# A change to a kernel

A Trainium2 kernel in raw Bass. Each change is traced through the code before it is run; then its result is given, and at the end why.

## The inputs

From the reference program:

~~~python
D_MODEL = 1024
BATCH = 1
SEQ = 512
DEPTH = 1
MEM_LEN = 256
RET_HEADS = 4
RET_HEAD_DIM = 128
RET_WIDTH = RET_HEADS * RET_HEAD_DIM
DIFF_HEADS = 4
DIFF_HALF_DIM = 64
DIFF_V_DIM = 2 * DIFF_HALF_DIM
DIFF_WIDTH = DIFF_HEADS * DIFF_V_DIM
MIX_WIDTH = RET_WIDTH + DIFF_WIDTH
IN_COLS = 4 * RET_WIDTH + 3 * DIFF_WIDTH
MEM_HEADS = 4
MEM_HEAD_DIM = D_MODEL // MEM_HEADS
D_FF = 2816
CHUNK = 128
Q_BLOCK = 128
EPS = 1e-6
NEG_BIG = -1e30
NEG_INF = -1e30
BIG = 1e30
NSA_HEADS = 16
NSA_GROUPS = 4
NSA_HPG = NSA_HEADS // NSA_GROUPS
NSA_DH = 64
NSA_SCALE = NSA_DH ** -0.5
CMP_BLOCK = 32
CMP_STRIDE = 16
CMP_HIDDEN = 128
SEL_BLOCK = 64
SEL_TOPK = 16
N_LOCAL_FORCED = 2
WINDOW = 512
SEL_QBLOCK = 32
WIN_QBLOCK = 128
ML_HEADS = 4
ML_DH = 128
ML_CHUNK = 64
CONV_WIDTH = 4
MEM_DH = 128
MEM_SCALE = MEM_DH ** -0.5
D_FF_2 = -(-8 * D_MODEL // (3 * 256)) * 256
N_BRANCH = 3
NSA_Q = NSA_HEADS * NSA_DH
NSA_KV = NSA_GROUPS * NSA_DH
ML_W = ML_HEADS * ML_DH
def setup_inputs(seed=0):
    out = dict(first_inputs(seed))
    for name, value in second_inputs(seed + 1).items():
        if name != "x":
            out[name + "_2"] = value
    return out
def setup_inputs(seed=0):
    import zlib
    import numpy as np
    out = dict(_drawn_inputs(seed))
    spreads = {}
    factors = {'norm_ffn1': 3.304,
     'ret_norm': 5.545,
     'diff_q_norm': 4.184,
     'diff_k_norm': 4.155,
     'diff_norm': 3.497,
     'norm_mem_q': 8.0,
     'norm_mem_kv': 8.0,
     'mem_q_norm': 8.0,
     'mem_k_norm': 8.0,
     'norm_ffn2': 6.054,
     'cmp_pe_k_2': 64.0,
     'ml_conv_b_2': 28.545,
     'g_mem_2': 5.377,
     'cmp_w1_k_2': 5.018,
     'cmp_w2_k_2': 5.064,
     'cmp_pe_v_2': 8.0,
     'ml_head_g_2': 8.0}
    for name, (base, spread) in spreads.items():
        noise = np.random.default_rng([zlib.crc32(name.encode()), seed]).standard_normal(out[name].shape)
        drawn = base * np.exp(spread * noise) if base else spread * noise
        out[name] = __import__('jax').numpy.asarray(drawn.astype(out[name].dtype))
    for name, factor in factors.items():
        out[name] = (out[name] * factor).astype(out[name].dtype)
    return out
~~~

## The kernel

This version passes the check below. Parts that the changes do not touch are left out, as marked.

~~~python
from contextlib import ExitStack, contextmanager
import numpy as np
import concourse.bass as bass
from concourse import mybir
F32 = mybir.dt.float32
F32R = mybir.dt.float32r
ACT = mybir.ActivationFunctionType
ALU = mybir.AluOpType
AX = mybir.AxisListType
P = 128
D = 1024
T = 512
M = 256
KD = D // P
TT = T // P
# ... lines 16 to 21 left out
CMP_L, CMP_S, CMP_N = 32, 16, 31
# ... lines 23 to 37 left out
NPAR = C_PE + CMP_L
K_ID, K_ONE, K_BLK = 0, 128, 256
# ... lines 40 to 46 left out
NORM = dict(stats=1, free3=1, rcp=1, roots=1, spreads=1, h32s=KD, hhis=KD, hlos=KD)
# ... lines 48 to 50 left out
RESCALE = dict(stats=1, free3=1, rcp=1, roots=1, spreads=1, xs=KD, squares=KD, taken=KD - 1)
# ... lines 52 to 57 left out
ADD_Z = dict(stats=1, free3=1, rcp=1, roots=1, spreads=1, dve=KD, xs=KD, squares=KD, taken=KD - 1)
ADD_Z_LAST = dict(stats=1, free3=1, rcp=1, roots=1, spreads=1, dve=KD, xs=KD)
MEM_NORM = dict(stats=1, free3=1, rcp=1, rinv=1, mems=1)
MIX = dict(products=36, splits=36, highs=36, free0=8, free1=8, free2=7, free3=2, free4=25, free5=25, free6=17, free7=9,
           strips=4, decays=4, scores=48, stats=17, spreads=16, sqs=16, rcp=16, rinv=16, normed=16, negmax=16, exps=32,
           dve=71, probs=16, turned=16, outs=8, gated=3, cats=4, hhis=KD, hlos=KD, plows=3, xs=8, squares=KD, sums=KD - 1,
# ... lines 64 to 66 left out
KV1 = dict(products=16, pieces=2, free0=2, free1=2, free2=2, free3=2, free4=1, free5=1, free6=1, free7=1, sqs=1, rcp=1, rinv=1,
           turned=1, dve=2)
MEMA = dict(products=16, splits=16, highs=16, free0=4, free1=4, free2=4, free4=4, free5=4, free6=8, free7=4, stats=4,
            spreads=4, sqs=4, rcp=4, rinv=4, normed=4, scores=8, negmax=8, dve=20, probs=8, turned=8, outs=8, hhis=KD,
            hlos=KD, plows=3, xs=8, squares=KD, sums=KD - 1, cleared=1)
CMP = dict(products=4, splits=4, highs=4, free0=2, free1=2, dve=2, acts=2, stats=2, free3=2, turned=2, free6=2)
STEPS = 16 * GROUPS
QUARTERS = STEPS // 4
NSA = dict(products=16, splits=16, highs=16, free0=7, free1=7, free2=9, free3=STEPS, free4=STEPS + GROUPS,
           free5=STEPS + GROUPS, free6=STEPS, free7=5, twins=GROUPS, cscores=2 * GROUPS, cmps=GROUPS, cexps=GROUPS,
           cprobs=GROUPS, cturned=GROUPS, scores=2 * STEPS, exps=2 * STEPS, probs=2 * STEPS, turned=2 * STEPS, outs=8,
# ... lines 78 to 82 left out
GATES = dict(outs=1, free7=1, gates=1, acts=5, free2=1, dve=4, stats=2, free3=2, turned=1, free6=1)
SPREAD = dict(scores=8, free4=4, free5=4)
ML = dict(products=4, splits=4, highs=4, free0=2, free1=1, free2=1, heads=1, dve=15, convs=2, exps=4, scores=4, free4=2,
          free5=2, outs=1, turned=1, free6=1, free7=1, sqs=1, stats=1, free3=1, rcp=1, rinv=1, cats=1)
KV2 = dict(products=8, free0=1, free1=1, free4=1, free5=1)
MEM2 = dict(products=4, splits=4, highs=4, free0=2, free1=2, scores=8, free4=4, free5=4, negmax=8, dve=16, probs=8,
            turned=8, free6=8, outs=4, free7=4)
# ... lines 90 to 108 left out
    def at(self, name, more=0):
        value = self.base.get(name, 0) + more
        if self.turn is not None and self.events.get(name, 0):
            value = self.turn * self.events[name] + value
        return value
# ... lines 114 to 126 left out
def build(nc, xT, memT, mem2T, par, con, tab, headtab, w8, w7, w4, gatew, cmpw1, cmpw2, outT):
    with ExitStack() as ctx:
# ... lines 129 to 134 left out
        bank = [ctx.enter_context(nc.psum_tensor(f"bank{b}", [P, 512], F32)) for b in range(8)]
# ... lines 136 to 169 left out
        w1c = big[:, :].rearrange("p (l h) -> p l h", l=CMP_L)
# ... lines 171 to 177 left out
        kvc = hid[:, 8:13, :]
# ... lines 179 to 185 left out
        rows = hid[:, 18:22, :]
# ... lines 187 to 199 left out
        ident, ones, blocks64 = consts[:, K_ID:K_ID + P], consts[:, K_ONE:K_ONE + P], consts[:, K_BLK:K_BLK + P]
# ... lines 201 to 228 left out
        products = sem("panel_products")
        stats = sem("sums_over_partitions")
        scores = sem("scores_made")
        turned = sem("probs_turned")
# ... lines 233 to 266 left out
        splits = sem("panels_split")
# ... lines 268 to 271 left out
        def _(sp):
# ... lines 273 to 371 left out
            done = TOTAL["xs"] - KD
            for k in range(KD):
                sp.wait_ge(xs, done + k + 1)
# ... lines 375 to 377 left out
        def _(pool):
            n = Counts()
            pool.memset(nought, 0.0)
            def clear_sum(stat):
                pool.wait_ge(stats, n.at("stats", stat))
# ... lines 383 to 402 left out
            def split_turns(turns, events, panels, last=None, between=None):
                with n.turns(pool, turns, events) as i:
                    for nth, j in enumerate(panels):
                        split(nth, j, "act" if last is None else last[nth] if nth < 2 else panels[nth - 2] + 1)
                        if nth == 1 and between is not None:
                            between(i)
# ... lines 409 to 474 left out
            pool.wait_ge(stats, n.at("stats"))
# ... lines 476 to 495 left out
        def _(pe):
# ... lines 497 to 509 left out
            def h_panel(nth, out, stationary_tokens=False, ready=None, between=None, moving=(hhi, hlo),
                        kt=KD, start=True, stop=True):
                high, low = (parts[nth % 2][:, c, :, :] for c in range(2))
                mhi, mlo = moving
                pe.wait_ge(splits, n.at("splits", nth + 1))
                if stationary_tokens:
                    for t in range(TT):
                        tokens = slice(t * P, (t + 1) * P)
                        if t >= 1 and between is not None:
                            between(t)
                        for k in range(KD):
                            pe.matmul(out(t), mhi[:, k, tokens], high[:, k, :], start=(k == 0), stop=False)
                            pe.matmul(out(t), mhi[:, k, tokens], low[:, k, :], start=False, stop=False)
                            mm = pe.matmul(out(t), mlo[:, k, tokens], high[:, k, :], start=False, stop=(k == KD - 1))
                else:
                    for k in range(kt):
                        if ready is not None:
                            pe.wait_ge(hhis, ready - kt + k + 1)
                        pe.matmul(out, high[:, k, :], mhi[:, k, :], start=(start and k == 0), stop=False)
                        pe.matmul(out, low[:, k, :], mhi[:, k, :], start=False, stop=False)
                    if between is not None:
                        between()
                    for k in range(kt):
                        if ready is not None:
                            pe.wait_ge(hlos, ready - kt + k + 1)
                        mm = pe.matmul(out, high[:, k, :], mlo[:, k, :], start=False, stop=(stop and k == kt - 1))
                mm.then_inc(products, 1)
            def emptied(b, more=0):
                pe.wait_ge(free[b], n.at(f"free{b}", more))
            def stat(k, matrix, *sources):
# ... lines 540 to 544 left out
                mm.then_inc(stats, 1)
# ... lines 546 to 548 left out
            def norm_columns():
# ... lines 550 to 558 left out
                mm.then_inc(stats, 1)
            def tile_columns(k, freed=0):
# ... lines 561 to 566 left out
                mm.then_inc(taken if k < KD - 1 else stats, 1)
# ... lines 568 to 572 left out
            def norm_spread():
                pe.wait_ge(roots, n.at("roots", 1))
                for t in range(TT):
                    mm = pe.transpose(bank[3][:, t * P:(t + 1) * P], root_ms[:, t:t + 1].to_broadcast([P, P]), ident)
# ... lines 577 to 580 left out
            def ffn(memory=False):
# ... lines 582 to 584 left out
                with n.turns(pe, KF // 2, FFN_UP):
                    for u in range(2):
                        emptied(0, u)
                        h_panel(2 * u, bank[0][:, :], ready=h_done if u == 0 else None)
                        emptied(1, u)
                        h_panel(2 * u + 1, bank[1][:, :])
# ... lines 591 to 593 left out
                for c, k in enumerate(CHUNKS):
                    for m in range(KD):
                        if c == 0:
                            emptied(m)
                        h_panel(c * KD + m, bank[m][:, :], ready=None if m else n.at("hlos", sum(CHUNKS[:c + 1])),
                                moving=stores[c % 2], kt=k, start=(c == 0), stop=(c == len(CHUNKS) - 1))
                n.past(FFN_DOWN)
            def out_product(events):
                for m in range(KD):
# ... lines 603 to 608 left out
                    h_panel(m, bank[m % 2][:, :], ready=None if m else n.at("hlos", KD))
# ... lines 610 to 616 left out
            def turn_probs(k, tile, source, p):
                pe.wait_ge(probs, n.at("probs", p))
                emptied(6, k)
                for b in range(tile):
                    mm = pe.transpose(bank[6][:, b * P:(b + 1) * P], source[:, b * P:(b + 1) * P], ident)
                mm.then_inc(turned, 1)
# ... lines 623 to 661 left out
            for h in range(HEADS):
                for c in range(2):
                    for t in range(MT):
                        mm = pe.transpose(bank[h][:, c * M + t * P:c * M + (t + 1) * P],
                                          km[:, 2 * (h // 2) + t, (2 * (h % 2) + c) * P:(2 * (h % 2) + c + 1) * P], ident)
            mm.then_inc(turned, 1)
# ... lines 668 to 671 left out
            def values(p, banks, ready=None):
                q, (high, low) = p % 4, (parts[p % 2][:, c, :, :] for c in range(2))
                pe.wait_ge(splits, n.at("splits", p + 1))
                for t in range(TT):
                    tokens = slice(t * P, (t + 1) * P)
# ... lines 677 to 685 left out
                for t in range(TT):
                    tokens = slice(t * P, (t + 1) * P)
# ... lines 688 to 708 left out
            def column_sums(v, matrix=ones[:, 0:1]):
# ... lines 710 to 716 left out
                mm.then_inc(stats, 1)
            def spread(v, w=1):
                pe.wait_ge(rinvs, n.at("rinv", v + 1))
                for t in range(TT):
                    r = rinv[:, t * P:(t + 1) * P] if w == 2 else root_ms[:, t:t + 1].to_broadcast([P, P])
                    mm = pe.transpose(bank[3][:, t * P:(t + 1) * P], r, ident)
# ... lines 723 to 739 left out
            def paired_scores(i, row):
                if row == 0:
                    pe.wait_ge(normed, n.at("normed", NORM_K[i] + 1))
                for m in range(2):
                    half = slice(64 * m, 64 * m + 64)
                    emptied(4 + m, 1 + 6 * i + row)
                    pe.matmul(bank[4 + m][:, 0:(row + 1) * P], qs[half, 0, row * P:(row + 1) * P],
                              ks[half, 0, 0:(row + 1) * P], start=True, stop=True).then_inc(scores, 1)
            def turn_row(i, row):
                pe.wait_ge(probs, n.at("probs", 4 * i + row + 1))
                emptied(6, 1 + 4 * i + row)
                for b in range(row + 1):
                    mm = pe.transpose(bank[6][:, b * P:(b + 1) * P], o_sb[:, row % 2, b * P:(b + 1) * P], ident)
                mm.then_inc(turned, 1)
# ... lines 754 to 766 left out
            pe.matmul(bank[3][:, 0:2], ones[0:64, :], lprod[0:64, :], start=True, stop=True).then_inc(stats, 1)
# ... lines 768 to 904 left out
            def query_sums(h):
# ... lines 906 to 911 left out
                mm.then_inc(stats, 1)
# ... lines 913 to 921 left out
            def turn_pair(h, pair):
                pe.wait_ge(probs, n.at("probs", 2 * h + pair + 1))
                emptied(6, 2 * h + pair)
                for j in range(MT):
                    for s in range(2):
                        mm = pe.transpose(bank[6][:, j * M + s * P:j * M + (s + 1) * P],
                                          exm[2 * pair + s][:, j * P:(j + 1) * P], ident)
                mm.then_inc(turned, 1)
# ... lines 930 to 966 left out
            query(1, 0, 24)
            for h in range(HEADS - 1):
                a, b = 2 * h + 2, 2 * h + 3
                query(a, 0, 3)
                query_sums(h)
                query(a, 3, 9)
                spread(h)
                query(a, 9, 15)
                memory_scores(h, 0)
                query(a, 15, 19)
                memory_scores(h, 1)
                query(a, 19, 24)
                query(b, 0, 6)
                turn_pair(h, 0)
                query(b, 6, 14)
                turn_pair(h, 1)
                query(b, 14, 20)
                memory_out(h, 0)
                memory_out(h, 1)
                query(b, 20, 24)
            h = HEADS - 1
            query_sums(h)
            finished(8, 0, 3)
            spread(h)
            finished(8, 3, 6)
            memory_scores(h, 0)
            finished(9, 0, 2)
            memory_scores(h, 1)
            finished(9, 2, 5)
            turn_pair(h, 0)
            finished(9, 5, 6)
            finished(8, 0, 6, True)
            turn_pair(h, 1)
            finished(9, 0, 6, True)
            memory_out(h, 0)
            memory_out(h, 1)
            last_pair(8)
            last_pair(9)
            for p in range(10, 16):
                query(p, 0, 24)
            n.past(MEMA)
            norm()
            n.past(NORM)
            ffn(True)
            def second_keys(h, a=0, b=KD):
                if a == 0:
                    pe.wait_ge(loaded[h], 16 * n.at(f"loads{h}", 1))
                    if h == 0:
                        pe.wait_ge(mems, n.at("mems"))
                    if h % 2 == 0:
                        emptied(h // 2)
                for k in range(a, b):
                    mm = pe.matmul(bank[h // 2][:, h % 2 * M:(h % 2 + 1) * M], slot[h][:, k, :], memh[:, k, :],
                                   start=(k == 0), stop=(k == KD - 1))
                if b == KD:
                    mm.then_inc(products, 1)
            def second_values(q):
                pe.wait_ge(loaded[q], 16 * n.at(f"loads{q}", 2))
                for t in range(MT):
                    if q == 0:
                        emptied(4 + t)
                    out = bank[4 + t][:, :].rearrange("p (h c) -> p h c", h=HEADS)
                    for j in range(2):
                        mm = pe.matmul(out, memh[:, 2 * q + j, t * P:(t + 1) * P], slot[q][:, j::2, :],
                                       start=(q == 0 and j == 0), stop=(q == 3 and j == 1))
                mm.then_inc(products, 1)
            second_keys(0)
            norm_columns()
            second_keys(1)
            norm_spread()
            for k in range(KD):
                second_keys(2 + k // 4, 2 * (k % 4), 2 * (k % 4) + 2)
                tile_columns(k, RESCALE["free3"])
            second_values(0)
            n.past(RESCALE)
            norm_spread()
            n.past(NORM)
            for q in range(1, 4):
                second_values(q)
            n.past(KV2)
# ... lines 1047 to 1068 stand in the diff
                mm = pe.matmul(bank[3][0:4, t * P:T], lf[:, 1, t, :], tables[:, K_CUM:K_CUM + T - t * P],
                               start=(t == 0), stop=(t == TT - 1))
            mm.then_inc(stats, 1)
            emptied(6)
            for t in range(TT):
                pe.matmul(bank[6][0:4, t * P:T], lf[:, 2, t, :], tables[:, K_CUM:K_CUM + T - t * P],
                          start=(t == 0), stop=False)
            for t in range(TT):
# ... lines 1077 to 1102 stand in the diff
            for g in range(GROUPS):
                mm = pe.matmul(bank[6][:, 64 * g:64 * (g + 1)], hidv[:, g, :, :].rearrange("p a b -> p (a b)"),
                               w2[:, P:P + 64], start=True, stop=True)
            mm.then_inc(turned, 1)
            n.past(CMP)
            def sparse_panel(c, a, b):
                p, out = c if c < 3 else c + 4, bank[c % 2][:, :]
                high, low = (parts[p % 2][:, part, :, :] for part in range(2))
                if a == 0:
                    pe.wait_ge(splits, n.at("splits", p + 1))
                    emptied(c % 2, earlier(c))
                for m in range(a, b):
                    k = m // 2 if m < 16 else m - 16
                    mm = pe.matmul(out, (low if m < 16 and m % 2 else high)[:, k, :], (hhi if m < 16 else hlo)[:, k, :],
                                   start=(m == 0), stop=(m == 23))
                if b == 24:
                    mm.then_inc(products, 1)
            def sparse_values(q, a, b):
                high, low = (parts[(3 + q) % 2][:, part, :, :] for part in range(2))
                if a == 0:
                    pe.wait_ge(splits, n.at("splits", 3 + q + 1))
                for m in range(a, b):
                    t, j = (m // 4, m // 2 % 2) if m < 16 else ((m - 16) // 2, m % 2)
                    at = (0, 1, 2, 7)[t]
                    if q == 0 and m < 16 and m % 4 == 0:
                        emptied(at, (2, 1, 0, 0)[t])
                    out = bank[at][:, :].rearrange("p (h c) -> p h c", h=GROUPS)
                    mm = pe.matmul(out, (hhi if m < 16 else hlo)[:, 2 * q + j, t * P:(t + 1) * P],
                                   (low if m < 16 and m % 2 else high)[:, j::2, :],
                                   start=(q == 0 and m < 16 and m % 4 == 0), stop=(q == 3 and m >= 16 and j == 1))
                if b == 24:
                    mm.then_inc(products, 1)
            def woven(first, count, piece):
                while count:
                    p, a = divmod(first, 24)
                    b = min(24, a + count)
                    piece(p, a, b)
                    first, count = first + b - a, count - (b - a)
            def compressed_scores(g):
                for odd in range(2):
                    emptied((3 * g + odd) % 2, earlier(3 * g + odd) + 1)
                    emptied(4 + odd, 17 * g)
                if g == 0:
                    emptied(3)
                for t in range(TT):
                    for pair in range(2):
                        for odd in range(2):
                            half, at = slice(64 * odd, 64 * odd + 64), (2 * t + pair) * 32
                            mm = pe.matmul(bank[4 + odd][:, at:at + CMP_N], q_of[g][half, pair, t * P:(t + 1) * P],
                                           kc_of[half, g, :], start=True, stop=True)
                            if t == TT - 1 and pair == 1:
                                mm.then_inc(cscores, 1)
            def turn_compressed(g):
                pe.wait_ge(cprobs, n.at("cprobs", g + 1))
                emptied(2, 1 + 2 * g)
                for t in range(TT):
                    mm = pe.transpose(bank[2][:, t * P:(t + 1) * P], ssum[:, t * P:(t + 1) * P], ident)
                mm.then_inc(cturned, 1)
            def sparse_scores(s):
                g, pair, br, row = s // 16, s // 8 % 2, s // 4 % 2, s % 4
                if s % 16 == 0:
                    pe.wait_ge(twins, 32 * n.at("twins", g + 1))
                for odd in range(2):
                    half = slice(64 * odd, 64 * odd + 64)
                    emptied(4 + odd, 17 * g + 1 + s % 16)
                    pe.matmul(bank[4 + odd][:, 0:(row + 1) * P], q_of[g][half, pair, row * P:(row + 1) * P],
                              k_of[g][half, br, 0:(row + 1) * P], start=True, stop=True).then_inc(scores, 1)
            def turn_sparse(s):
                pe.wait_ge(probs, n.at("probs", 2 * s + 2))
                for odd in range(2):
                    emptied((6, 3)[odd], s)
                    for b in range(s % 4 + 1):
                        mm = pe.transpose(bank[(6, 3)[odd]][:, b * P:(b + 1) * P],
                                          exs[(2 * s + odd) % 4][:, b * P:(b + 1) * P], ident)
                    mm.then_inc(turned, 1)
            def sparse_out(c):
                g, pair, br = c // 4, c // 2 % 2, c % 2
                out = bank[(7, 2)[pair]]
                emptied(6, 4 * c + 4)
                emptied(3, 4 * c + 4)
# ... lines 1183 to 1224 left out
            for s in range(8):
                scores_of(s, [ident[0:4, s % 4:s % 4 + 1].to_broadcast([4, P])],
                          [rows[0:4, 1 if s < 4 else 3, :]], T)
# ... lines 1228 to 1231 left out
            def mlstm_turn(tails):
                emptied(0)
                h_panel(0, bank[0][:, :])
                emptied(1)
                h_panel(1, bank[1][:, :], between=tails[0])
                emptied(2)
                h_panel(2, lambda t: bank[2][:, t * P:(t + 1) * P], True)
                emptied(0, 1)
                h_panel(3, bank[0][:, :])
# ... lines 1241 to 1256 left out
                mm.then_inc(turned, 1)
# ... lines 1258 to 1313 left out
            with n.turns(pe, KD, MERGE):
                for j, (k0, kt) in enumerate(((0, 8), (8, 4), (12, 4))):
                    emptied(0, j)
                    h_panel(j, bank[0][:, :])
# ... lines 1318 to 1329 left out
        def _(act):
# ... lines 1331 to 1349 left out
            def column_root():
# ... lines 1351 to 1353 left out
                copy(rinv[:, :], bank[3][:, :], 3)
            def head_square(k, half, source, read):
                act.wait_ge(stats, n.at("stats", read))
                act.activation(sqh[:, half, 0:source.shape[1]], source, ACT.Square).then_inc(sqs, 1)
            def copy(out, source, b, scale=1.0):
                act.activation(out, source, ACT.Copy, scale=scale).then_inc(free[b], 1)
# ... lines 1360 to 1379 left out
            def z_square(k):
                act.wait_ge(products, n.at("products", k + 1))
                square(k, k % 2, bank[k % 2][:, :])
                copy(hid[:, k, :], bank[k % 2][:, :], k % 2)
# ... lines 1384 to 1414 left out
            def z_square_down(m):
                act.wait_ge(products, n.at("products", DOWN - KD + m + 1))
                square(m, m % 2, bank[m][:, :])
                copy(big8[:, m, :], bank[m][:, :], m)
# ... lines 1419 to 1456 left out
            def place_turned(k, i, blocks):
                act.wait_ge(turned, n.at("turned", k + 1))
                copy(PT[:, 0:blocks, i * P:(i + 1) * P],
# ... lines 1460 to 1478 left out
            for f in range(2):
                for t in range(MT):
                    b, at = 2 * f + t, 4 * f + 2 * t
                    act.activation(km[:, b, 0:M], bank[b][:, 0:M], ACT.Copy, scale=root_ms[:, at:at + 1])
                    copy(km[:, b, M:2 * M], bank[b][:, M:2 * M], b, root_ms[:, at + 1:at + 2])
            act.wait_ge(turned, n.at("turned", 1))
            for h in range(HEADS):
                copy(km[:, h, :], bank[h][:, :], h)
            act.wait_ge(products, n.at("products", 16))
            for f in range(2):
                for t in range(MT):
                    copy(vm[:, t, f * 512:(f + 1) * 512], bank[4 + 2 * f + t][:, :], 4 + 2 * f + t)
            n.past(KV1)
            def head_squares(v, b, out, gain):
                if v >= 2:
                    act.wait_ge(stats, n.at("stats", v))
                act.activation(sqh[:, v % 2, :], bank[b][:, :], ACT.Square).then_inc(sqs, 1)
                copy(out, bank[b][:, :], b, gain)
# ... lines 1497 to 1503 left out
            def row_exponentials(i, row):
                act.wait_ge(negmaxs, n.at("negmax", 4 * i + row + 1))
                for m in range(2):
                    a, width = 2 * (row % 2) + m, (row + 1) * P
# ... lines 1508 to 1523 left out
            act.wait_ge(stats, n.at("stats", 1))
            act.activation(le, bank[3][:, 0:2], ACT.Exp).then_inc(free[3], 1)
            act.wait_ge(products, n.at("products", 8))
            for t in range(TT):
                copy(vd[:, t, :], bank[4 + t][:, :], 4 + t)
            for i in range(HEADS):
                q, k, rq, rk, rg = range(8 + 5 * i, 13 + 5 * i)
                if i >= 1:
                    act.wait_ge(products, n.at("products", rg - 5 + 1))
                    act.wait_ge(cats, n.at("cats", i - 1))
                    copy(silu[:, 0, :], bank[(rg - 5 - 8) % 3][:, :], (rg - 5 - 8) % 3)
# ... lines 1535 to 1555 left out
                copy(qs[:, 1, :], bank[(rq - 8) % 3][:, :], (rq - 8) % 3)
# ... lines 1557 to 1563 left out
                copy(ks[:, 1, :], bank[(rk - 8) % 3][:, :], (rk - 8) % 3)
# ... lines 1565 to 1582 left out
            act.wait_ge(outs, n.at("outs", 2 * i + 2))
            head_squares(NORM_R[i], 7, hid[:, i, :], params[:, C_RET:C_RET + 1])
            head_root(NORM_R[i])
            act.wait_ge(normed, n.at("normed", NORM_D[i] + 1))
            high_tile(7)
            act.wait_ge(cats, n.at("cats", HEADS))
            high_tile(3)
            for p in range(30, 36):
                high_part(p, p % RING, p - 1, load=1 + p // RING)
                x_square(p - 30)
            for k in range(KD - 2, KD):
                x_square(k)
            n.past(MIX)
            norm()
            def query_tiles(h):
                for c in range(2):
                    p = 2 * h + c
                    act.wait_ge(products, n.at("products", p + 1))
                    if c == 0 and h >= 1:
                        act.wait_ge(stats, n.at("stats", h))
                    made = act.activation(sqh[:, c, :], bank[c][:, :], ACT.Square)
                    if c == 1:
                        made.then_inc(sqs, 1)
                    copy((qs, ks)[h % 2][:, c, :], bank[c][:, :], c, gqk[:, c:c + 1])
                    dense_high(p + 2, 2)
                head_root(h)
            def memory_exponentials(h, pair):
                act.wait_ge(negmaxs, n.at("negmax", 2 * h + pair + 1))
                for s in range(2):
                    a = 2 * pair + s
                    made = act.activation(exm[a][:, 0:M], bank[4 + pair][:, s * M:(s + 1) * M], ACT.Exp,
                                          bias=negmax4[:, a:a + 1], accum_out=esum[:, a:a + 1])
                made.then_inc(free[4 + pair], 1)
            def place_pair(h, pair):
                act.wait_ge(turned, n.at("turned", 2 * h + pair + 1))
                copy(PT[:, 2 * (h % 2):2 * (h % 2) + 2, pair * M:(pair + 1) * M],
                     bank[6][:, :].rearrange("p (j n) -> p j n", j=MT), 6)
            for h in range(HEADS):
                query_tiles(h)
                if h == HEADS - 1:
                    for k in range(3):
                        high_tile(k)
                if h >= 1:
                    for c in range(2):
                        act.wait_ge(outs, n.at("outs", 2 * h - 1 + c))
                        copy(hid[:, 2 * h - 2 + c, :], bank[(7, 2)[c]][:, :], (7, 2)[c])
                if h == HEADS - 1:
                    for k in range(3, 6):
                        b = (7, 2)[k % 2]
                        act.wait_ge(free[b], n.at(f"free{b}", k // 2 + 1))
                        high_tile(k)
                memory_exponentials(h, 0)
                memory_exponentials(h, 1)
                place_pair(h, 0)
                place_pair(h, 1)
            for c in range(2):
                act.wait_ge(outs, n.at("outs", 7 + c))
                act.activation(hhi[:, 6 + c, :], bank[(7, 2)[c]][:, :], ACT.Copy).then_inc(hhis, 1)
            act.dma_start(memh[:, :, :], mem2T).then_inc(mem_loaded, 16)
            for p in range(10, 16):
                high_part(p, p % RING, p - 1, load=1 + p // RING)
                x_square(p - 10)
            for k in range(KD - 2, KD):
                x_square(k)
            n.past(MEMA)
            norm(ffn=True)
            ffn_of_memory(2)
            act.wait_ge(products, n.at("products"))
            act.dma_start(w1c[:, :, :], cmpw1).then_inc(cmp_loaded, 16)
            column_root()
            for k in range(KD):
                act.wait_ge(xs, n.at("xs", k + 1))
                tile_square(k, x[:, k, :])
            n.past(RESCALE)
            norm()
            act.wait_ge(products, n.at("products", 8))
            for b in range(2):
                copy(k2[:, 2 * b:2 * b + 2, :], bank[b][:, :].rearrange("p (h m) -> p h m", h=2), b)
            for t in range(MT):
                copy(v2[:, t, :], bank[4 + t][:, :], 4 + t)
# ... lines 1663 to 1668 stand in the diff
            act.wait_ge(free[2], n.at("free2", 1))
            act.activation(lf[:, 3, :, :], ifp[:, :, 4:8], ACT.Abs).then_inc(acts, 1)
            act.wait_ge(acts, 2)
# ... lines 1672 to 1682 stand in the diff
            for g in (2, 3):
                place_group(g)
            all_n, bias_at = GROUPS * CMP_N, GROUPS * CMP_N
            act.wait_ge(stats, n.at("stats", 1))
            act.activation(pebias[:, 0:1], bank[3][:, bias_at:bias_at + 1], ACT.Copy).then_inc(acts, 1)
            act.wait_ge(acts, n.at("acts", 1))
            act.activation(hidk, bank[3][:, 0:all_n], ACT.Silu, bias=pebias[:, 0:1]).then_inc(free[3], 1)
            act.wait_ge(turned, n.at("turned", 1))
            act.activation(pebias[:, 1:2], bank[6][:, bias_at:bias_at + 1], ACT.Copy).then_inc(acts, 1)
            act.wait_ge(acts, n.at("acts", 2))
            act.wait_ge(dves, n.at("dve", 2))
            for a in range(4):
                mm = act.activation(hidv[:, :, a, 0:CMP_N], bank[6][:, 0:all_n].rearrange("p (g b) -> p g b", g=GROUPS),
                                    ACT.Silu, bias=pebias[:, 1:2])
            mm.then_inc(free[6], 1)
            act.wait_ge(stats, n.at("stats", 2))
            copy(kc_all, bank[3][:, 0:all_n], 3)
            n.past(CMP)
            def query_or_key(c):
                g, p = c // 3, c if c < 3 else c + 4
                act.wait_ge(products, n.at("products", p + 1))
                if c % 3 < 2:
                    copy(q_of[g][:, c % 3, :], bank[c % 2][:, :], c % 2, 64 ** -0.5)
                    return
                k, b = k_of[g], c % 2
                act.activation(k[0:64, 0, :], bank[b][0:64, :], ACT.Copy, scale=-1.0)
                copy(k[64:P, 1, :], bank[b][64:P, :], b, -1.0)
                act.wait_ge(free[b], n.at(f"free{b}", earlier(c) + 1))
                act.dma_start(k[64:P, 0, :], k[0:64, 0, :]).then_inc(twins, 16)
                act.dma_start(k[0:64, 1, :], k[64:P, 1, :]).then_inc(twins, 16)
            def place_sparse(s):
                row = s % 4
                for odd in range(2):
                    act.wait_ge(turned, n.at("turned", 2 * s + odd + 1))
                    b = (6, 3)[odd]
                    copy(PTs[odd][:, 0:row + 1, row * P:(row + 1) * P],
                         bank[b][:, 0:(row + 1) * P].rearrange("p (a b) -> p a b", a=row + 1), b)
            def sparse_exponentials(s):
                for odd in range(2):
                    b, k, width = 4 + odd, (2 * s + odd) % 4, (s % 4 + 1) * P
                    act.wait_ge(free[b], n.at(f"free{b}", s // 16 * 17 + 1 + s % 16 + 1))
                    act.activation(exs[k][:, 0:width], scs[k][:, 0:width], ACT.Exp, bias=least[:, k:k + 1], scale=-1.0,
                                   accum_out=esum[:, k:k + 1]).then_inc(exps, 1)
            for c in range(3):
                query_or_key(c)
            panels_made = 3 * 24
            for s in range(STEPS + 3):
                g, p = s // 16, s % 16
                if s == 5:
                    act.wait_ge(products, n.at("products", 7))
                    for t, b in enumerate((0, 1, 2, 7)):
                        copy(v_sparse[:, t, :], bank[b][:, :], b)
                if p == 5 and s < STEPS:
                    act.wait_ge(cturned, n.at("cturned", g + 1))
                    copy(PTc, bank[2][:, :], 2)
                if 2 <= s < STEPS + 2:
                    place_sparse(s - 2)
                if s < STEPS:
                    sparse_exponentials(s)
                if s < STEPS and p == 0:
                    act.wait_ge(cmps, n.at("cmps", g + 1))
                    act.activation(e16, c16, ACT.Exp).then_inc(cexps, 1)
                if s >= 10 and s % 8 == 3 or s == STEPS + 2:
                    c = (s - 8) // 8
                    act.wait_ge(outs, n.at("outs", c + 1))
                    copy(hid[:, c, :], bank[(7, 2)[c % 2]][:, :], (7, 2)[c % 2])
                fill = V_FILL[p] if g == 0 and p < len(V_FILL) else FILL[p] if 0 < g < GROUPS - 1 and p < len(FILL) else (0, 0)
                if s >= 5:
                    for c in range(panels_made // 24, (panels_made + sum(fill)) // 24):
                        query_or_key(c)
                    panels_made += sum(fill)
            n.past(NSA)
            for s in range(8):
                act.wait_ge(scores, n.at("scores", s + 1))
                copy((negM if s < 4 else emb)[:, s % 4, :], bank[4 + s % 2][:, :], 4 + s % 2,
                     -1.0 if s < 4 else 1.0)
            n.past(SPREAD)
            act.wait_ge(pads, 1)
            with n.turns(act, HEADS, ML):
                for c in range(2):
                    act.wait_ge(products, n.at("products", c + 1))
                    copy(xp[:, c, 3:T + 3], bank[c][:, :], c)
# ... lines 1765 to 1768 left out
                copy(vs[:, :], bank[2][:, :], 2)
# ... lines 1770 to 1775 left out
                act.wait_ge(turned, n.at("turned", 1))
# ... lines 1777 to 1780 left out
            def second_query_tile(p):
                act.wait_ge(products, n.at("products", p + 1))
                copy(qs[:, p % 2, :], bank[p % 2][:, :], p % 2, P ** -0.5)
            second_query_tile(0)
            def second_out(h):
                act.wait_ge(outs, n.at("outs", h + 1))
                copy(hid[:, 12 + h, :], bank[7][:, :], 7)
# ... lines 1788 to 1823 left out
        def _(dve):
            n = Counts()
            means = [0]
            def reciprocal_mean(k, r, scale, eps, width=T):
                dve.wait_ge(stats, n.at("stats", k + 1))
# ... lines 1829 to 1843 left out
            def column_mean():
                dve.wait_ge(stats, n.at("stats", 1))
# ... lines 1846 to 1861 left out
            def ffn_up():
                done = 0
                for turns, early in EARLY:
                    with n.turns(dve, turns, FFN_UP) as i:
                        for u in range(2):
                            dve.wait_ge(free[0], n.at("free0", u + 1))
                            dve.wait_ge(products, n.at("products", 2 * u + 2))
                            dve.tensor_tensor(tile(hid, i * 2 + (2 * done + u)), silu[:, u, :], bank[1][:, :],
                                              ALU.mult).then_inc(free[1], 1)
                    done += turns
# ... lines 1872 to 1942 left out
            done = [0]
            def step(instruction):
                instruction.then_inc(dves, 1)
                done[0] += 1
                return done[0]
            def inverse_mean(v, scale, eps, w=1):
                dve.wait_ge(stats, n.at("stats", 1 + v + 1))
# ... lines 1950 to 1960 left out
            def row_scores(i, row):
                width = (row + 1) * P
                for m in range(2):
                    a = 2 * (row % 2) + m
                    dve.wait_ge(scores, n.at("scores", 12 * i + 2 * row + m + 1))
                    dve.tensor_tensor_reduce(scm[a][:, 0:width], bank[4 + m][:, 0:width], strip[:, T - width:T], 1.0, -3e38,
                                             ALU.add, ALU.max, maxs4[:, a:a + 1]).then_inc(free[4 + m], 1)
                for m in range(2):
                    dve.wait_ge(free[4 + m], n.at(f"free{4 + m}", 1 + 6 * i + row + 1))
                at = slice(2 * (row % 2), 2 * (row % 2) + 2)
                dve.tensor_scalar(negmax4[:, at], maxs4[:, at], -1.0, None, ALU.mult).then_inc(negmaxs, 1)
            def row_difference(i, row):
                width, a = (row + 1) * P, 2 * (row % 2)
                r0, r1 = rsm[:, a:a + 1], rsm[:, a + 1:a + 2]
                e0, e1 = exm[a][:, 0:width], exm[a + 1][:, 0:width]
                dve.wait_ge(exps, n.at("exps", 8 * i + 2 * row + 2))
# ... lines 1977 to 1981 left out
                if 4 * i + row >= 2:
                    dve.wait_ge(turned, n.at("turned", 4 * i + row - 1))
                dve.scalar_tensor_tensor(o_sb[:, row % 2, 0:width], e1, r1, e0, ALU.mult, ALU.add).then_inc(probs, 1)
# ... lines 1985 to 2060 left out
            assert done[0] == MIX["dve"], done
            n.past(MIX)
            norm(G_MEMQ)
            done[0] = 0
            def memory_maxima(h, pair):
                at = slice(2 * pair, 2 * pair + 2)
# ... lines 2067 to 2071 left out
            def memory_probs(h, pair):
                at = slice(2 * pair, 2 * pair + 2)
# ... lines 2074 to 2079 left out
            for h in range(HEADS):
                dve.wait_ge(stats, n.at("stats", h + 1))
# ... lines 2082 to 2105 left out
            assert done[0] == MEMA["dve"], done
# ... lines 2107 to 2128 left out
            dve.wait_ge(turned, n.at("turned", 1))
            dve.tensor_copy(rows[0:4, 0, :], bank[6][0:4, :]).then_inc(free[6], 1)
            dve.wait_ge(free[6], n.at("free6", 1))
            dve.tensor_tensor_scan(rows[0:4, 1, :], rows[0:4, 0, :], rows[0:4, 0, :], 0.0, ALU.max,
                                   ALU.max).then_inc(dves, 1)
            dve.wait_ge(dves, n.at("dve", 4))
            dve.wait_ge(stats, n.at("stats", 1))
            dve.tensor_tensor(rows[0:4, 2, :], bank[3][0:4, :], rows[0:4, 1, :], ALU.add).then_inc(free[3], 1)
            dve.wait_ge(stats, n.at("stats", 2))
# ... lines 2138 to 2140 left out
            dve.tensor_copy(kvc[:, GROUPS, 0:CMP_L], params[:, C_PE:C_PE + CMP_L]).then_inc(dves, 1)
# ... lines 2142 to 2144 left out
            dve.wait_ge(turned, n.at("turned", 2))
            for a in range(4):
                rows_a, at = slice(32 * a, 32 * a + 32), a // 2 * P + 64 * (a % 2)
# ... lines 2148 to 2151 left out
            done[0] = 0
# ... lines 2153 to 2188 left out
            def sparse_probs(s):
                g, pair, br, row, a = s // 16, s // 8 % 2, s // 4 % 2, s % 4, 2 * s % 4
# ... lines 2191 to 2193 left out
                for odd in range(2):
                    e, gate = exs[a + odd][:, 0:(row + 1) * P], 12 * g + 3 * (2 * pair + odd) + 1 + br
                    dve.tensor_scalar(e, e, rsm[:, a + odd:a + odd + 1], gates[:, row, gate:gate + 1], ALU.mult,
# ... lines 2197 to 2207 left out
            assert done[0] == NSA["dve"], done
            n.past(NSA)
            n.past(SPREAD)
            dve.wait_ge(turned, n.at("turned"))
# ... lines 2212 to 2251 left out
            done[0] = 0
# ... lines 2253 to 2289 left out
TOTAL = {"xs": 1 + 2 * KD + 3 * KD}
# ... lines 2291 to 2294 left out
def _tables():
# ... lines 2296 to 2305 left out
    for t in range(TT):
        ok = (np.arange(CMP_N)[None, :] * CMP_S + CMP_L - 1) <= (t * P + r)[:, None]
# ... lines 2308 to 2318 left out
def kernel(**inputs):
# ... lines 2320 to 2323 left out
    I = {k: _np.asarray(v) for k, v in inputs.items()}
    def W(name):
        return I[name][0]
    def cols(start, width=P):
        return slice(start, start + width)
# ... lines 2329 to 2414 left out
~~~

## The check

Each version is built for the chip and then run in the instruction-level simulator with its race detector on. The run must end, and the outputs must be finite and agree with the reference within bounds. A version can fail by a data race, a semaphore race, a deadlock, NaN or inf, wrong values, a read of memory that it has not written, or a refusal by the build. The simulator fills memory that was never written with NaN and refuses most reads of bytes that still belong to an earlier tile.

## Change 1, to the kernel above

~~~diff
--- before.py
+++ after.py
@@ -1047,22 +1047,30 @@
             def group_product(g):
                 emptied(g % 2, g // 2)
                 h_panel(g, bank[g % 2][:, :], ready=None if g else n.at("hlos"))
+            def gate_columns():
+                emptied(6, 1)
+                emptied(3, 1)
+                for t in range(TT):
+                    mm = pe.matmul(bank[3][:, 4 * t:4 * t + 4], rows[0:4, 0, t * P:(t + 1) * P], ident[0:4, 0:4],
+                                   start=True, stop=True)
+                mm.then_inc(stats, 1)
             pe.wait_ge(tables_loaded, 16)
             pe.wait_ge(params_loaded, 16)
             pe.wait_ge(cmp_loaded, 48)
+            group_product(0)
             pe.wait_ge(h32s, n.at("h32s"))
             emptied(7)
             for k in range(KD):
                 mm = pe.matmul(bank[7][0:GATE_COLS, :], gate_w[:, k, :], h32[:, k, :], start=(k == 0), stop=(k == KD - 1))
             mm.then_inc(outs, 1)
-            group_product(0)
+            group_product(1)
             emptied(7, 1)
             emptied(2)
             for t in range(TT):
                 mm = pe.matmul(bank[2][:, t * GATE_COLS:(t + 1) * GATE_COLS], gate_rows[:, t * P:(t + 1) * P],
                                ident[0:GATE_COLS, 0:GATE_COLS], start=True, stop=True)
             mm.then_inc(gates_made, 1)
-            group_product(1)
+            group_product(2)
             pe.wait_ge(dves, n.at("dve", 3))
             emptied(3)
             for t in range(TT):
@@ -1077,26 +1085,22 @@
                 mm = pe.matmul(bank[6][0:4, t * P:(t + 1) * P], ifp[:, t, 0:4], ident, start=False,
                                stop=(t == TT - 1))
             mm.then_inc(turned, 1)
-            group_product(2)
-            emptied(6, 1)
-            emptied(3, 1)
-            for t in range(TT):
-                mm = pe.matmul(bank[3][:, 4 * t:4 * t + 4], rows[0:4, 0, t * P:(t + 1) * P], ident[0:4, 0:4],
-                               start=True, stop=True)
-            mm.then_inc(stats, 1)
+            emptied(1, 1)
+            h_panel(3, bank[1][:, :], between=gate_columns)
             n.past(GATES)
-            group_product(3)
             emptied(0, 2)
             emptied(1, 2)
             pe.wait_ge(dves, n.at("dve", 1))
             width = (GROUPS + 1) * CMP_N
-            for row, b, done in ((slice(0, 64), 3, stats), (slice(64, P), 6, turned)):
-                emptied(b)
-                for l in range(CMP_L):
+            emptied(3)
+            emptied(6)
+            for l in range(CMP_L):
+                for row, b, done in ((slice(0, 64), 3, stats), (slice(64, P), 6, turned)):
                     mm = pe.matmul(bank[b][:, 0:width].rearrange("p (g b) -> p g b", b=CMP_N), w1c[row, l, :],
                                    kvc[row, :, l:l + CMP_S * (CMP_N - 1) + 1:CMP_S],
                                    start=(l == 0), stop=(l == CMP_L - 1))
-                mm.then_inc(done, 1)
+                    if l == CMP_L - 1:
+                        mm.then_inc(done, 1)
             emptied(3, 1)
             pe.matmul(bank[3][:, 0:GROUPS * CMP_N], w2[:, 0:P], hidk, start=True, stop=True).then_inc(stats, 1)
             emptied(6, 1)
@@ -1663,6 +1667,11 @@
             n.past(KV2)
             act.wait_ge(outs, n.at("outs", 1))
             copy(gate_rows, bank[7][0:GATE_COLS, :], 7)
+            def place_group(g):
+                act.wait_ge(products, n.at("products", g + 1))
+                copy(kvc[:, g, :], bank[g % 2][:, :], g % 2)
+            place_group(0)
+            place_group(1)
             act.wait_ge(gates_made, 1)
             g4 = bank[2][:, 0:TT * GATE_COLS].rearrange("p (t c) -> p t c", t=TT)
             act.activation(gates[:, :, :], g4[:, :, 0:48], ACT.Sigmoid).then_inc(acts, 1)
@@ -1672,11 +1681,6 @@
             act.activation(lf[:, 3, :, :], lf[:, 3, :, :], ACT.Exp, scale=-1.0).then_inc(acts, 1)
             act.wait_ge(acts, 3)
             act.activation(lf[:, 3, :, :], lf[:, 3, :, :], ACT.Ln, bias=1.0).then_inc(acts, 1)
-            def place_group(g):
-                act.wait_ge(products, n.at("products", g + 1))
-                copy(kvc[:, g, :], bank[g % 2][:, :], g % 2)
-            for g in (0, 1):
-                place_group(g)
             act.wait_ge(free[3], n.at("free3", 1))
             act.activation(rows[0:4, 3, :], rows[0:4, 2, :], ACT.Exp, scale=-1.0).then_inc(acts, 1)
             n.past(GATES)
~~~

### Trace

1. Hunks in order.
- PE, hunk 1: defines `gate_columns` (waits on free6 and free3, four matmuls `rows[0:4, 0]` -> bank 3, one `stats` increment). `group_product(0)` moves ahead of the `h32s` wait and the bank 7 gate matmuls. `group_product(1)` moves ahead of the bank 2 matmuls, and `group_product(2)` ahead of the `dves` wait and bank 3.
- PE, hunk 2: the old `group_product(2)`, inline gate columns and `group_product(3)` become `emptied(1, 1)` plus `h_panel(3, bank[1], between=gate_columns)`, before `n.past(GATES)`. The compression loops swap: `l` outer, banks 3 and 6 inner, both `emptied` calls first, the increment on the last `l`.
- ACT: `place_group(0)` and `(1)` move ahead of `wait_ge(gates_made, 1)`. They write `kvc[:, 0:2]`, read banks 0 and 1, and increment free0 and free1.

2. Do the counts in `n` survive moving panel 3 before `n.past(GATES)`? `GATES = dict(outs=1, free7=1, gates=1, acts=5, free2=1, dve=4, stats=2, free3=2, turned=1, free6=1)` has no `splits`, `products`, `free0`, `free1` or `hlos`. So `n.at("splits", 4)` and `n.at("free1", 1)` have the same value on either side of it. `emptied(0, 2)` and `emptied(1, 2)` after it still match `CMP` with free0=2, free1=2. Panel 3 uses `parts[1]` and bank 1, as `group_product(3)` did. No count shifts.

3. `between()` is called without arguments in the non-token branch of `h_panel`, and `gate_columns()` takes none. It runs once, after 16 high matmuls and before the 8 low ones. Its `emptied(6, 1)` and `emptied(3, 1)` are evaluated before `n.past(GATES)`, so they mean the first GATES event on each bank, as before.

4. Does the insert disturb the open group in bank 1? `gate_columns` writes only bank 3, columns 0:16. By the Trainium skill's PSUM page, `first_mm` clears the bits of one bank's quadrants only, so the bits of bank 1 stay set and the low matmuls accumulate. Within bank 3 each of the four matmuls is a complete start/stop write on disjoint columns, so a later clear loses no sum.

5. Bank handover for the groups. g=0: `emptied(0, 0)` waits for free0 through KV2, whose free0 and free1 come from the ACT copies of banks 0 and 1 into `k2`. g=1: `emptied(1, 0)`, likewise. g=2: `emptied(0, 1)` needs one copy, `place_group(0)`. g=3: `emptied(1, 1)` needs `place_group(1)`. The overwritten data has been read in each case.

6. Could PE and ACT wait on each other? PE order: product 1, gate matmul (outs), product 2, `emptied(7, 1)`, gates_made, `emptied(0, 1)`, product 3. ACT order: outs 1, copy `gate_rows` (free7), products 1, free0, products 2, free1, gates_made. Product 2 is issued before PE's wait on free7, and free7 needs only outs. ACT reaches free0 before gates_made, while PE needs free0 only after issuing gates_made. There is no cycle.

7. The later chain: PE waits for dve 3, writes bank 3 (stats 1) and bank 6 (turned 1), then does the high half of panel 3, then waits for free6 1 and free3 1. DVE gives free6 after `wait_ge(turned, n.at("turned", 1))`, and free3 after stats 1 and its own scan. Neither printed wait needs product 4. ACT's `wait_ge(free[3], n.at("free3", 1))` is met by the same DVE instruction. ACT then reaches `place_group(2)` and `(3)`, and products 3 and 4 follow without another ACT event.

8. New dependency: stats 2 of GATES now comes after split 4. Would the splitter wait for that stats before split 4? Pool's split code in this phase is left out, as are the DVE lines before `turned`. A printed `pool.wait_ge(stats, n.at("stats"))` stands close to the end of Pool's block, without its surrounding base; it cannot be placed in this phase from the printed lines. Panel 3 uses `parts[1]`, whose previous user is panel 1, already finished. The ACT stream printed between KV2 and `n.past(CMP)` makes no high part, so ACT's move starves no split. The risk stays unproved.

9. Does anything lose its order when `group_product(0)` precedes the `h32s` wait? It reads `parts[0]`, `hhi` and `hlo`. `ready=n.at("hlos")` waits per k for both `hhis` and `hlos`: for k=0 at base-7, for k=7 at the full base. The gate matmuls still follow `pe.wait_ge(h32s, ...)`. Panels 1 to 3 pass `ready=None`, after panel 0 has waited for all eight.

10. Who could still use `kvc[:, 0:2]` (hid tiles 8 and 9) when ACT writes them earlier? ACT waits for outs 1 and for products, so every earlier PE read is over, the gate matmuls over `gate_w` and `h32` included. `rows = hid[:, 18:22, :]` is disjoint from `hid[:, 8:13, :]`. The bank 2 matmuls read `gate_rows`, whose definition is left out, as are those of `lf` and `ifp`; no printed line puts them inside tiles 8 and 9. Reads of the FFN's `hid` preceded KV2's products.

11. Bank 2: its matmuls follow `emptied(7, 1)`, which orders the ACT write of `gate_rows`, and `emptied(2)`. The ACT Sigmoid waits for gates_made. The new ACT copies between touch banks 0 and 1 while PE may be writing bank 2, so no bank is shared. While ACT copies bank 0, PE may write bank 1; it comes back to bank 0 only through `emptied(0, 1)`.

12. Compression loop by hand. l=0: rows 0:64 -> bank 3 with start, rows 64:128 -> bank 6 with start. l=15: both without start or stop. l=31: bank 3 with stop and `stats` +1, then bank 6 with stop and `turned` +1. Each bank receives the same 32 products in the same l order, over 155 columns. The adjacent row tiles differ; the skill forbids two row tiles in one bank at once, but these use two banks. Both handovers come first: `emptied(3)` needs both GATES free3 events, `emptied(6)` the one free6. The DVE addition and the `tensor_copy` of bank 6 are therefore finished.

13. Does hoisting `emptied(6)` above the bank 3 matmuls make a cycle? Its event is the `rows` copy by DVE, already demanded by `gate_columns`. `emptied(3)` needs DVE's second bank 3 read, which waits for stats 2 from `gate_columns`, issued earlier. It closes.

14. Reads in that loop: `kvc` groups 0 to 3 are covered by `emptied(0, 2)` and `emptied(1, 2)`, i.e. `place_group(2)` and `(3)`, with ACT being in order. Group 4 comes from DVE's copy of `params`, covered by `wait_ge(dves, n.at("dve", 1))`. `w1c` is covered by `cmp_loaded` 48, still ahead of everything.

15. Semaphore increments: `stats`, `turned`, `products` and `outs` in this stretch all come from PE, whose matmuls complete in program order by the skill. The sequence on `stats` remains cumulative sum, gate columns, keys hidden layer, then `kc`. ACT's and DVE's values 1 and 2 name the same events as before. `acts` keeps its order, since `place_group` does not increment it.

16. The printed code shows no fault. The riskiest new accesses are `place_group(0)` writing `kvc` before the gates are finished, closed by `act.wait_ge(outs, n.at("outs", 1))` and the products wait, and bank 3 being written inside panel 3, closed by `emptied(3, 1)`. What remains is a hidden wait on Pool or an alias in the left-out definitions. The forecast is a pass.

Verdict before the run: it passes the check (chance of passing: 86 in 100).

### Result

The version passed the check. It also gave the right result on a Trainium2 chip.

## Why change 1 passed

A near version failed with a data race:

~~~text
PsumBankConflict: PSUM bank conflict (core 0): PE WRITE(bank1) and the earlier Activation READ(bank1) both use PSUM bank 1, partitions 0-31, and nothing orders them: the earlier instruction is Activation instruction #631 and engine PE is only synchronized with Activation instructions through #630.
Prior Instruction I-10450 : ACT Activation wait:S[panel_products]>=230 out=[dt.float32@hid_set+4608:[[11264, 128], [1, 512]]] in=[dt.float32@bank1_set:[[512, 128], [1, 512]], 0, 1, 0] func=ActivationFunctionType.Copy  update:S[bank1_free]++1
[cut]
~~~

From that version to this one:

~~~diff
--- before.py
+++ after.py
@@ -1086,4 +1086,5 @@
                                stop=(t == TT - 1))
             mm.then_inc(turned, 1)
+            emptied(1, 1)
             h_panel(3, bank[1][:, :], between=gate_columns)
             n.past(GATES)
@@ -1671,4 +1672,5 @@
                 copy(kvc[:, g, :], bank[g % 2][:, :], g % 2)
             place_group(0)
+            place_group(1)
             act.wait_ge(gates_made, 1)
             g4 = bank[2][:, 0:TT * GATE_COLS].rearrange("p (t c) -> p t c", t=TT)
@@ -1680,5 +1682,4 @@
             act.wait_ge(acts, 3)
             act.activation(lf[:, 3, :, :], lf[:, 3, :, :], ACT.Ln, bias=1.0).then_inc(acts, 1)
-            place_group(1)
             act.wait_ge(free[3], n.at("free3", 1))
             act.activation(rows[0:4, 3, :], rows[0:4, 2, :], ACT.Exp, scale=-1.0).then_inc(acts, 1)
~~~

The easiest place to break is bank 1. Panel 3 is written there while group 1 was made there two panels earlier, and ACT must first copy group 1 out into `kvc`. Panel 3 is now a bare `h_panel(3, bank[1][:, :], between=gate_columns)`, so it lacks the `emptied(g % 2, g // 2)` that `group_product` gave it. The added `emptied(1, 1)` replaces that wait: it asks for one free1 event, which `place_group(1)` gives through `copy(kvc[:, g, :], bank[g % 2][:, :], g % 2)`.

The near version lacked this wait and kept `place_group(1)` after the `Ln`. Its message names a PE write of bank 1 against ACT instruction #631, an ACT Copy from bank 1 to `hid_set+4608`. Since 4608 / 512 = 9, that is hid tile 9, group 1 of `kvc`. PE was synchronized with ACT only through #630. The rule comes from the message: one bank, partitions 0-31, two engines, nothing orders them. The PSUM page gives the same rule for bank and quadrant.

The new wait makes no cycle. ACT's `place_group(1)` needs only earlier PE events, and it precedes `act.wait_ge(gates_made, 1)`. The `emptied(6, 1)` and `emptied(3, 1)` waits inside the panel need DVE events whose printed PE inputs were issued before the panel.

The trace in hindsight. Step 5 decided it: "g=3: `emptied(1, 1)` needs `place_group(1)`". The near version's message confirms that this was the pair to close. The last step named other accesses as riskiest, `place_group(0)` and bank 3, although bank 1 was the delicate one. Steps 7, 8 and 10 rested partly on left-out Pool and DVE lines and left-out definitions. The result settles their open doubts for this version: no deadlock, no race and no wrong values in the simulator, and a right result on the chip.

To carry over. When a helper call that contains the bank's handover wait is replaced by its bare inner call, check that the wait is restored with the same count, and that the copy which meets it needs nothing that PE issues later.
